# A change to a kernel

A Trainium2 kernel in raw Bass. Each change is traced through the code before it is run; then its result is given, and at the end why.

## The inputs

From the reference program:

~~~python
D_MODEL = 1024
BATCH = 1
SEQ = 256
DEPTH = 1
N_MEM = 256
GDN_HEADS = 4
GDN_DK = 128
GDN_DV = 128
GDN_CONV = 4
GDN_CHUNK = 64
DIFF_HEADS = 4
DIFF_DQK = 64
DIFF_DV = 2 * DIFF_DQK
Q_BLOCK = 128
XA_HEADS = 4
XA_DH = D_MODEL // XA_HEADS
N_EXPERTS = 32
TOP_K = 4
D_FF = D_MODEL
SWIGLU_ALPHA = 1.702
SWIGLU_LIMIT = 7.0
MOE_BLOCK = 128
LN_EPS = 1e-5
RMS_EPS = 1e-6
DEEPNORM_ALPHA = (2 * DEPTH) ** 0.25
DEEPNORM_BETA = (8 * DEPTH) ** -0.25
GDN_QK_W = GDN_HEADS * GDN_DK
GDN_V_W = GDN_HEADS * GDN_DV
DIFF_QK_W = DIFF_HEADS * 2 * DIFF_DQK
DIFF_V_W = DIFF_HEADS * DIFF_DV
MIX_WIDTH = GDN_V_W + DIFF_V_W
IN_SIZES = (GDN_QK_W, GDN_QK_W, GDN_V_W, GDN_V_W, GDN_HEADS, GDN_HEADS, DIFF_QK_W, DIFF_QK_W, DIFF_V_W)
IN_COLS = sum(IN_SIZES)
kernel_name = 'hybrid_gdn_diffattn_memxattn_moe_deepnorm'
~~~

The reference program's inputs, by name, type and shape:

~~~text
x: float32 [1, 256, 1024]
mem: float32 [1, 256, 1024]
w_in: float32 [1, 1024, 3592]
gdn_conv_w: float32 [1, 4, 1, 1536]
gdn_a_log: float32 [1, 4]
gdn_dt_bias: float32 [1, 4]
gdn_norm_w: float32 [1, 128]
diff_lq1: float32 [1, 64]
diff_lk1: float32 [1, 64]
diff_lq2: float32 [1, 64]
diff_lk2: float32 [1, 64]
diff_norm_w: float32 [1, 128]
w_out: float32 [1, 1024, 1024]
ln1_g: float32 [1, 1024]
ln1_b: float32 [1, 1024]
xa_wq: float32 [1, 1024, 1024]
xa_wk: float32 [1, 1024, 1024]
xa_wv: float32 [1, 1024, 1024]
xa_wo: float32 [1, 1024, 1024]
ln2_g: float32 [1, 1024]
ln2_b: float32 [1, 1024]
router_w: float32 [1, 1024, 32]
router_b: float32 [1, 32]
exp_w_gate: float32 [1, 32, 1024, 1024]
exp_b_gate: float32 [1, 32, 1024]
exp_w_up: float32 [1, 32, 1024, 1024]
exp_b_up: float32 [1, 32, 1024]
exp_w_down: float32 [1, 32, 1024, 1024]
exp_b_down: float32 [1, 32, 1024]
ln3_g: float32 [1, 1024]
ln3_b: float32 [1, 1024]
~~~

## The kernel

This version passes the check below. Parts that the changes do not touch are left out, as marked.

~~~python
from contextlib import ExitStack
import numpy as np
import concourse.bass as bass
from concourse import mybir
F32 = mybir.dt.float32
I32 = mybir.dt.int32
ALU = mybir.AluOpType
ACT = mybir.ActivationFunctionType
AX_X = mybir.AxisListType.X
P = 128
D_MODEL = 1024
SEQ = 256
TB = SEQ // P
KC = D_MODEL // P
HALF = D_MODEL // 2
# ... lines 16 to 28 left out
XA_SCALE = 256 ** -0.5
NEG = -3.0e38
N_EXPERTS = 32
# ... lines 32 to 38 stand in the diff
C_QK, C_VZ, C_BA, C_DQK, C_DV, IN_COLS = 0, 1024, 2048, 2056, 3080, 3592
K_ID, K_IOTA, K_UT, K_US, K_ONE, K_CM, K_SOLVE = 0, 128, 192, 320, 448, 576, 960
R_KEY, R_AT, R_KEYCOL, R_E, R_MINUS_E = 0, 32, 65, 66, 67
# ... lines 42 to 46 left out
K_END = K_RANK + N_RANK
def rank_at_position():
    heavy, light = list(range(FIRST_EXPERTS, 16)), list(range(16, N_EXPERTS))
# ... lines 50 to 59 stand in the diff
    c = np.arange(P)[None, :]
    out = np.zeros((P, K_END), np.float32)
    out[:, K_ID:K_ID + P] = r == c
# ... lines 63 to 81 left out
def unit_table():
# ... lines 83 to 92 left out
    u += [("WS", "D"), ("sc3_0", "D"), ("sc3_1", "D"), ("km2", "A"), ("aT2", "A"), ("O1", "A")]
    u += [("km3", "A"), ("aT3", "A"), ("vm0", "A"), ("OD0", "A"), ("OD1", "A"), ("vm1", "A")]
    u += [("mixT0", "A"), ("mixT1", "D"), ("mixT2", "A"), ("mixT3", "D")]
    u += [("h0", "D"), ("h1", "D"), ("h2", "D"), ("x1T0", "A"), ("x1T1", "A"), ("h3", "D"), ("x1T2", "A"), ("x1T3", "D")]
    u += [("xq0", "A"), ("xq1", "A"), ("xs0", "D"), ("xq2", "A"), ("xs1", "D"), ("xq3", "A"), ("xs2", "D")]
# ... lines 98 to 110 stand in the diff
    return UNIT_AT[name] % 8
def before_in_bank(name):
    return LAST_USE[name] if name in LAST_USE else UNITS[UNIT_AT[name] - 8][0]
def emptied(name):
    at = UNIT_AT[name]
# ... lines 116 to 125 left out
SLOTS = 6
G0, U0, G1, U1, D0, D1 = range(6)
ROLE_INPUT = ["exp_w_gate", "exp_w_up", "exp_w_gate", "exp_w_up", "exp_w_down", "exp_w_down"]
ROLE_FOLLOWS = [13, 14, 11, 12, 15, 16]
ROLE_RELEASES = [13, 13, 15, 15, 16, 17]
ROLE_SLOT = [i % SLOTS for i in ROLE_FOLLOWS]
GATE, UP, DOWN = range(3)
# ... lines 133 to 137 left out
SLOT_COLS = 4 * D_MODEL
ROLE_EARLIER = [sum(i % SLOTS == s for i in range(N_ATT)) for s in ROLE_SLOT]
def trunk_kernel(nc, d, out):
    ctx = ExitStack()
    with ctx:
        def sb(name, cols, dt=F32, rows=P):
            return ctx.enter_context(nc.sbuf_tensor(name, [rows, cols], dt))
        def sem(name):
            return ctx.enter_context(nc.semaphore(name))
# ... lines 147 to 156 left out
        main = sb("main", sum(cols for _, cols in main_cols))
        region, start = {}, {}
        for name, cols in main_cols:
            start[name] = sum(region[n].shape[1] for n in region)
            region[name] = main[:, start[name]:start[name] + cols]
        (ring, conv_out, sz, memT_mem, mem_mem, dqk, dv, lt_mem, km, vm, kv_mem, xT_mem, ln_mem, m1_mem, at_mem, x_sb,
         tail_mem, conv_in) = (region[n] for n, _ in main_cols)
        odd_slot = {G0: start["conv_out"], U0: start["dqk"], G1: start["memT_mem"], U1: start["km"],
                    D0: start["kv_mem"], D1: start["ln_mem"]}
        def weights_at(role, odd):
# ... lines 167 to 173 stand in the diff
        xT = xT_mem[:, :].rearrange("p (k t) -> p k t", k=KC)
        mem3 = mem_mem[:, :].rearrange("p (b n) -> p b n", b=TB)
        memT = memT_mem[:, :].rearrange("p (k t) -> p k t", k=KC)
        cin = conv_in[:, :].rearrange("p (c t) -> p c t", c=CONV_CHUNKS)
        cout = conv_out[:, :].rearrange("p (c t) -> p c t", c=CONV_CHUNKS)
        qn, kn, vT = cout[:, 0:4, :], cout[:, 4:8, :], cout[:, 8:12, :]
        def pairs(mem, at, n=PAIRS):
# ... lines 181 to 201 left out
        ident = kst[:, K_ID:K_ID + P]
        upper = kst[:, K_UT:K_UT + P]
        strict = kst[:, K_US:K_US + P]
        ones = kst[:, K_ONE:K_ONE + P]
        causal = kst[:, K_CM:K_CM + 3 * P]
        iota = kst[:, K_IOTA:K_IOTA + TABLE]
# ... lines 208 to 213 left out
        products = conv_out[:, 1024:1280]
        diag, diag_X, diag_XT = (conv_out[:, 256 * i:256 * (i + 1)].rearrange("p (g c) -> p g c", g=PAIRS) for i in (5, 6, 7))
        ln_g, ln_b = ln_mem[:, 0:D_MODEL], ln_mem[:, D_MODEL:2 * D_MODEL]
        ln3_at = weights_at(G0, False)
        ln3_g, ln3_b = ring[:, ln3_at:ln3_at + D_MODEL], ring[:, ln3_at + D_MODEL:ln3_at + 2 * D_MODEL]
        at = [0]
# ... lines 220 to 230 left out
        begs = take(8)
# ... lines 232 to 242 left out
        mv_fin = [mv, take(2)]
        rstd_fin = [rstd, take(1)]
# ... lines 245 to 248 left out
        nblk, cumc = take(2), take(2)
        filling, own_key, rank, position = (take(1)[0:N_EXPERTS, :] for _ in range(4))
# ... lines 251 to 255 left out
        M, G, pos = (take(64) for _ in range(3))
# ... lines 257 to 271 left out
        erow = conv_in[0:1, 576:576 + 2 * TABLE]
        keys, at_rank, through_position, at_position = (
            conv_in[0:N_EXPERTS, at:at + n] for at, n in ((704, 32), (736, 32), (768, 32), (800, 33)))
        block_steps = conv_in[0:N_EXPERTS, 840:840 + SEQ // CAP - 1]
        mg, mu = (conv_in[:, 256 * i:256 * (i + 1)].rearrange("p (j f s) -> p j f s", j=4, f=2) for i in (4, 5))
        router_w = conv_in[:, 2048:2048 + KC * N_EXPERTS]
        router_w3 = router_w.rearrange("p (k e) -> p k e", k=KC)
        biased_w3 = at_mem[:, 0:KC * N_EXPERTS].rearrange("p (k e) -> p k e", k=KC)
        router_sums = at_mem[:, 256:256 + 2 * N_EXPERTS]
        x2T = [mem.rearrange("p (k t) -> p k t", k=KC) for mem in (at_mem, m1_mem)]
# ... lines 282 to 285 left out
        gsel_rows = conv_in[:, 2816:3072].rearrange("p (b s) -> p b s", b=TB)
        y_sb = tail_mem[:, 0:512]
        ebias = tail_mem[:, 512:1024]
        hT = kst[:, K_UT:K_UT + 256].rearrange("p (j f s) -> p j f s", j=4, f=2)
        selw = kst[:, K_CM + P:K_CM + P + TB * CAP].rearrange("p (b s) -> p b s", b=TB)
# ... lines 291 to 296 stand in the diff
        def bank(name):
            return banks[bank_at(name)]
        acc = [[bank(f"acc{2 * b + h}") for h in range(2)] for b in range(TB)]
        gu_bank, xgT_bank = bank("xg0"), bank("xgT0")
        guT_bank = y_bank = bank("etab")
        xg_bank = gselT_bank = bank("cum")
        unit_filled = sem("unit_filled")
        act_emptied = sem("act_emptied")
        dve_emptied = sem("dve_emptied")
        ring_full = [sem(f"ring_full{s}") for s in range(SLOTS)]
        odd_full = [sem(f"odd_full{role}") for role in range(6)]
        even_pair = [sem(f"even_pair{i}") for i in range(3)]
        odd_pair = {i: sem(f"odd_pair{i}") for i in (UP, DOWN)}
# ... lines 310 to 316 left out
        ld_ln = sem("ld_ln")
        y_zero = sem("y_zero")
        alpha_ready = sem("alpha_ready")
# ... lines 320 to 322 left out
        gu0_used = sem("gu0_used")
# ... lines 324 to 342 left out
        a_ready = sem("a_ready")
        mix_ready = sem("mix_ready")
        ln_ready = sem("ln_ready")
# ... lines 346 to 352 stand in the diff
        tab_ready = sem("tab_ready")
        sel_ready = sem("sel_ready")
        gsel_ready = sem("gsel_ready")
        xg_done, xg_copied = sem("xg_done"), sem("xg_copied")
        xgT_done, xgT_ready = sem("xgT_done"), sem("xgT_ready")
        gu_done, gu_copied = sem("gu_done"), sem("gu_copied")
# ... lines 359 to 361 left out
        d0_used = sem("d0_used")
        last_down = [sem(f"last_down{i}") for i in range(2)]
        sum_done, mean_ready, square_done = sem("sum_done"), sem("mean_ready"), sem("square_done")
        y_done, y_copied = sem("y_done"), sem("y_copied")
# ... lines 366 to 368 left out
        def wait_emptied(eng, name):
            engine, count = emptied(name)
            eng.wait_ge(act_emptied if engine == "A" else dve_emptied, count)
        block = ctx.enter_context(nc.Block())
        @block.sync
        def _(sp):
            for h in range(2):
                sp.dma_start(x3[:, 0, h * HALF:(h + 1) * HALF], d["x"][0, 0:P, h * HALF:(h + 1) * HALF]).then_inc(ld_x[h], 16)
            for k in range(4):
                sp.dma_start(slots[0][:, k, :], d["w_in"][0, k * P:(k + 1) * P, C_QK:C_QK + 1024])\
                    .then_inc(ring_full[0] if k == 3 else ld_first[k], 16)
            def load_needed_later():
                sp.dma_start(kst[:, K_ID + P:N_CONST], d["consts"][:, K_ID + P:N_CONST]).then_inc(ld_const, 16)
                for i, name in enumerate(["diff_lq1", "diff_lk1", "diff_lq2", "diff_lk2"]):
                    sp.dma_start(lam_raw[:, 64 * i:64 * i + 64], d[name][0:1, :].partition_broadcast(P)).then_inc(ld_vec, 16)
                for dst, name in ((gnw, "gdn_norm_w"), (dnw, "diff_norm_w")):
                    sp.dma_start(dst, d[name][0:1, :].partition_broadcast(P)).then_inc(ld_vec, 16)
                sp.dma_start(ln_mem[:, 0:N_SOLVE], d["consts"][:, K_SOLVE:K_RANK]).then_inc(ld_lev, 16)
                sp.dma_start(mem3, d["mem"][0].rearrange("(b p) n -> p b n", p=P)).then_inc(ld_mem, 16)
                sp.dma_start(rb, d["router_b"][0:1, :].partition_broadcast(P)).then_inc(ld_rt, 16)
            for i, (name, col, cols, half) in enumerate(ATTENTION_LOADS):
# ... lines 390 to 393 left out
                if i >= SLOTS:
                    sp.wait_ge(ring_used, i - SLOTS + 1)
                src = d[name][0, :, col:col + cols].rearrange("(k p) n -> p k n", p=P)
                if half is None:
                    dst = slot_mem[i % SLOTS].rearrange("p (k n) -> p k n", k=KC)
                else:
                    dst, src = slots[i % SLOTS], src[:, 4 * half:4 * half + 4, :]
                sp.dma_start(dst, src).then_inc(ring_full[i % SLOTS], 16)
            def load_role(role, e, odd):
                w = d[ROLE_INPUT[role]][0].rearrange("e (p h j) n -> e h p (j n)", h=2, j=4)
                h = (0, 0, 1, 1, 0, 1)[role]
                at = weights_at(role, odd)
# ... lines 406 to 411 stand in the diff
                src = w[bass.ds(e, 1), :, :].rearrange("e p n -> p (e n)")
                sp.dma_start(main[:, at:at + 2 * SLOT_COLS], src).then_inc(odd_pair[pair] if odd else even_pair[pair], 16)
            def load_first(role):
                sp.wait_ge(ring_used, ROLE_RELEASES[role])
                load_role(role, 0, odd=False)
            sp.wait_ge(mix_ready, 4)
# ... lines 418 to 420 left out
            sp.wait_ge(unit_filled, UNIT_AT["xs3"] + 1)
            load_role(U0, 1, odd=True)
            load_first(G1)
            load_first(U1)
            sp.wait_ge(unit_filled, UNIT_AT["oT3"] + 1)
            load_role(G1, 1, odd=True)
            load_role(U1, 1, odd=True)
# ... lines 428 to 436 stand in the diff
                w = d["exp_w_down"][0].rearrange("e (p h i j) n -> e h p i (j n)", h=2, i=2, j=2)
                at = weights_at(D1, True)
                for i in range(2):
                    cols = slice(at + i * SLOT_COLS // 2, at + (i + 1) * SLOT_COLS // 2)
                    sp.dma_start(main[:, cols], w[bass.ds(e, 1), 1, :, i, :].rearrange("e p n -> p (e n)")).then_inc(last_down[i], 16)
            def expert_at(p, ahead):
                return sp.value_load(itab[0:1, bass.ds(p + (T_ORDER + ahead), 1)], min_val=0, max_val=N_EXPERTS - 1)
            def load_even(p, ahead):
                done = blocks_through(p, ahead - 2)
                e = expert_at(p, ahead)
                sp.wait_ge(gu_done, done)
                load_pair(GATE, e, odd=False)
                load_pair(UP, e, odd=False)
                sp.wait_ge(y_done, done)
                load_pair(DOWN, e, odd=False)
            def load_odd(p, ahead):
                done = blocks_through(p, ahead - 2)
                e = expert_at(p, ahead)
                sp.wait_ge(gu0_used, done)
                load_role(G0, e, odd=True)
                sp.wait_ge(gu_done, done)
                load_pair(UP, e, odd=True)
                load_role(G1, e, odd=True)
                sp.wait_ge(y_done, done)
                load_pair(DOWN, e, odd=True)
            def load_halves(p, ahead, odd, last=False):
                done = blocks_through(p, ahead - 2)
                e = expert_at(p, ahead)
                sp.wait_ge(gu0_used, done)
                load_role(G0, e, odd)
                load_role(U0, e, odd)
                sp.wait_ge(gu_done, done)
                load_role(G1, e, odd)
                load_role(U1, e, odd)
                sp.wait_ge(d0_used, done)
                load_role(D0, e, odd)
                sp.wait_ge(y_done, done)
                if last:
# ... lines 475 to 481 stand in the diff
                load_odd(pair * 2, 5)
            load_even(N_EXPERTS - 4, 2)
            load_halves(N_EXPERTS - 4, 3, odd=True, last=True)
            sp.wait_ge(gu0_used, blocks_through(N_EXPERTS - 2))
            sp.dma_start(ln3_g, d["ln3_g"][0:1, :].partition_broadcast(P)).then_inc(ld_ln, 16)
            sp.dma_start(ln3_b, d["ln3_b"][0:1, :].partition_broadcast(P)).then_inc(ld_ln, 16)
            for h in range(2):
                cols = slice(h * HALF, (h + 1) * HALF)
                sp.wait_ge(out_ready, h + 1)
                sp.dma_start(out[0, 0:P, cols], x3[:, 0, cols]).then_inc(out_stored, 16)
            sp.wait_ge(out_stored, 64)
        @block.gpsimd
        def _(pool):
# ... lines 495 to 509 left out
            pool.wait_ge(unit_filled, UNIT_AT["ktok1"] + 1)
# ... lines 511 to 525 left out
            pool.wait_ge(unit_filled, UNIT_AT["x1T3"] + 1)
            pool.wait_ge(ld_ln, 32)
            pool.tensor_tensor(x3[:, 1, :], x3[:, 1, :], ln_g, ALU.mult)
            pool.drain()
            pool.tensor_tensor(x3[:, 1, :], x3[:, 1, :], ln_b, ALU.add).then_inc(ln_ready, 1)
            root(6, rstd_fin[0])
            root(7, rstd_fin[1])
# ... lines 533 to 538 stand in the diff
                    elif position == N_EXPERTS - 1 and role == D1:
                        for i in range(2):
                            pool.wait_ge(last_down[i], 16)
                    else:
                        pool.wait_ge(odd_full[role], 16 if position == 1 else 32)
                pool.sem_inc(odd_pair[pair] if position % 2 else even_pair[pair], 16)
# ... lines 545 to 557 left out
        def _(act):
            act.dma_start(ident, d["consts"][:, K_ID:K_ID + P]).then_inc(ld_ident, 16)
            for h in range(2):
                act.dma_start(x3[:, 1, h * HALF:(h + 1) * HALF], d["x"][0, P:SEQ, h * HALF:(h + 1) * HALF]).then_inc(ld_x[2 + h], 16)
# ... lines 562 to 568 left out
            def load_gains(name):
                act.dma_start(ln_g, d[name + "_g"][0:1, :].partition_broadcast(P)).then_inc(ld_ln, 16)
                act.dma_start(ln_b, d[name + "_b"][0:1, :].partition_broadcast(P)).then_inc(ld_ln, 16)
            def filled(name):
                act.wait_ge(unit_filled, UNIT_AT[name] + 1)
                return bank(name)
            def empty(name, dst, src=None, func=ACT.Copy, **kw):
                ps = filled(name)
                act.activation(dst, ps[:, :] if src is None else src(ps), func, **kw).then_inc(act_emptied, 1)
# ... lines 578 to 718 left out
            act.wait_ge(ln_ready, 2)
# ... lines 720 to 722 left out
            for h in range(2):
                act.dma_start(y_sb[64 * h:64 * h + N_EXPERTS, :], d["exp_b_down"][0][:, h * HALF:(h + 1) * HALF]).then_inc(ld_bdown, 16)
# ... lines 725 to 734 left out
            empty_oT(1)
            empty_pT(3)
            empty_oT(2)
# ... lines 738 to 746 stand in the diff
            act.activation(expl, expl, ACT.Exp).then_inc(rt_exp, 1)
            empty("GT", gselT, lambda ps: ps[:, 0:256])
            def block_copies(n):
                act.wait_ge(gu_done, n + 1)
# ... lines 751 to 757 left out
                act.wait_ge(y_done, n + 1)
                act.activation(y_sb, y_bank[:, :], ACT.Copy).then_inc(y_copied, 1)
            act.wait_ge(tab_ready, 1)
            last_n = last_block_number(act)
            def last_copies():
                act.wait_ge(gselT_done, last_n + 2)
                act.activation(gselT, gselT_bank[:, 0:256], ACT.Copy).then_inc(gselT_ready, 1)
                act.wait_ge(gu_done, last_n + 1)
# ... lines 766 to 768 left out
                act.wait_ge(y_done, last_n + 1)
# ... lines 770 to 782 left out
            for h in range(2):
                cols = slice(h * HALF, (h + 1) * HALF)
                act.wait_ge(out_ready, h + 3)
                act.dma_start(out[0, P:SEQ, cols], x3[:, 1, cols]).then_inc(out_stored, 16)
        @block.tensor
        def _(pe):
            def begin(name):
                u = UNIT_AT[name]
                if u >= 8:
                    wait_emptied(pe, before_in_bank(name))
                return bank(name)
            def need(*names):
                for name in names:
                    wait_emptied(pe, name)
            def arrived(i):
                pe.wait_ge(ring_full[i % SLOTS], 16 * (i // SLOTS + 1))
# ... lines 799 to 821 left out
            def used_up(n, after):
                pe.wait_ge(unit_filled, UNIT_AT[after] + 1)
                pe.sem_inc(ring_used, n)
# ... lines 825 to 1037 left out
            def xq_part(i, b):
                w = through(13, 14)
                ps = bank(f"xq{i}")
                for j in range(2):
                    for k in range(KC):
# ... lines 1043 to 1048 stand in the diff
                for b in range(TB):
                    for j in range(2):
                        last = pe.matmul(ps[:, b * 256:(b + 1) * 256], dqk3[:, 2 * h + j, b * P:(b + 1) * P], km3[:, 2 * h + j, :],
                                         start=(j == 0), stop=(j == 1))
# ... lines 1053 to 1110 left out
            pe.matmul(begin("rw")[:, 0:2 * N_EXPERTS], ones, router_sums, start=True, stop=True).then_inc(unit_filled, 1)
# ... lines 1112 to 1123 left out
            wo_steps(begin("wo2"), 2, range(0, 8)).then_inc(unit_filled, 1)
# ... lines 1125 to 1128 left out
            wo_steps(begin("wo1"), 1, range(0, 8)).then_inc(unit_filled, 1)
            need("wo2")
            tokens_T("x2T", 2, x3)
            bank_wo3 = begin("wo3")
            wo_steps(bank_wo3, 3, range(0, 4))
            need("wo1")
            tokens_T("x2T", 1, x3)
# ... lines 1136 to 1192 stand in the diff
                pe.wait_ge(cnt_ready, 1)
                ps = begin("cum")
                pe.wait_ge(ld_rank, 16)
                pe.matmul(ps[0:32, 0:1], through_position, nblk[0:32, 0:1], start=True, stop=True)
                pe.matmul(ps[0:32, 1:2], at_position[:, 1:33], expert_id, start=True, stop=False)
                pe.matmul(ps[0:32, 1:2], at_position[:, 0:32], minus_id, start=False, stop=True)
                pe.matmul(ps[0:1, 32:64], nblk[0:32, 0:1], through_position, start=True, stop=True)
                pe.matmul(ps[0:1, 64:96], expert_id, at_position[:, 0:32], start=True, stop=True).then_inc(unit_filled, 1)
# ... lines 1201 to 1206 left out
            def block_table():
                pe.wait_ge(cnt_ready, 2)
                ps = begin("etab")
                pe.matmul(ps[0:1, 0:TABLE], ones[0:32, 0:1], emask, start=True, stop=True)
                pe.matmul(ps[0:1, TABLE:2 * TABLE], cumc[0:32, 1:2], emask, start=True, stop=True).then_inc(unit_filled, 1)
# ... lines 1212 to 1219 left out
            def work(n, p, odd, first=False, last_block=False):
                def arrived(role):
                    if first:
                        pe.wait_ge(ring_full[ROLE_SLOT[role]], 16 * (ROLE_EARLIER[role] + 1))
                    elif last_block:
                        if role in (G0, G1):
                            pe.wait_ge(odd_full[role], 8 * N_EXPERTS)
                        elif role != D1:
                            pe.wait_ge(odd_full[role], 32)
                    elif odd and role in (G0, G1):
                        pe.wait_ge(odd_full[role], p * 8 + 8)
                    elif role in (G0, U0, D0):
                        if odd:
                            pe.wait_ge(odd_pair[PAIR_OF[role]], p * 8 + 8)
                        else:
                            pe.wait_ge(even_pair[PAIR_OF[role]], p * 8 + 16)
                def row(role, j):
                    at = weights_at(role, odd) + j * D_MODEL
# ... lines 1238 to 1243 left out
                def gate_up(k):
                    for side, role in ((0, (G0, G1)[k // 4]), (1, (U0, U1)[k // 4])):
                        for f in range(2):
                            at = 64 * side + CAP * f
                            hidden = row(role, k % 4).rearrange("p (c g j) -> p g c j", g=2, j=4)[:, f, :, :]
                            last = pe.matmul(gu_bank[at:at + CAP, :], xg_chunk(k), hidden, start=(k == 0), stop=(k == KC - 1))
                    return last
                arrived(G0)
# ... lines 1252 to 1262 stand in the diff
                    scatter(0)
                    scatter(1)
                    next_gates()
                    stay_busy(xgT_bank, 8)
                arrived(G1)
                arrived(U1)
                for k in range(4, KC):
# ... lines 1270 to 1277 stand in the diff
                    pe.wait_ge(ld_bdown, 32)
                if not last_block:
                    pe.wait_ge(sel_ready, n + 2)
                    pe.wait_ge(gselT_ready, n + 1)
                    gather(xg_bank).then_inc(xg_done, 1)
# ... lines 1283 to 1294 left out
                def down(f, role):
                    arrived(role)
                    for pair in range(2):
                        if last_block and role == D1:
                            pe.wait_ge(last_down[pair], 16)
                        for h in range(2):
                            for odd_j in range(2):
                                at, j = 64 * h + CAP * odd_j, 2 * pair + odd_j
# ... lines 1303 to 1306 left out
                down(0, D0).then_inc(d0_used, 1)
                if not last_block:
                    next_gates()
                down(1, D1).then_inc(y_done, 1)
            need("xgT0")
            work(0, 0, odd=False, first=True)
            pe.wait_ge(tab_ready, 1)
# ... lines 1314 to 1329 left out
        def _(dve):
            tt, ts, stt = dve.tensor_tensor, dve.tensor_scalar, dve.scalar_tensor_tensor
            def filled(name):
                dve.wait_ge(unit_filled, UNIT_AT[name] + 1)
                return bank(name)
# ... lines 1335 to 1337 left out
            dve.reduce_sum(ba_pick, ident.rearrange("p (c n) -> p n c", c=4)[:, 0:8, :], AX_X).then_inc(ba_picked, 1)
            for i in (0, 2, 1, 3):
                dve.tensor_copy(xT[:, 4 * (i % 2):4 * (i % 2) + 4, (i // 2) * P:(i // 2 + 1) * P], as3(filled(f"xT{i}"), 4)).then_inc(dve_emptied, 1)
            dve.wait_ge(ba_parted, 1)
            dve.tensor_copy(ba_parts, bank("ba")[:, 0:SEQ]).then_inc(ba_copied, 1)
            ps = filled("ba")
            dve.tensor_copy(ba, ps[:, SEQ:SEQ + 16]).then_inc(dve_emptied, 1)
            dve.tensor_copy(columns, filled("columns")[:, 0:80]).then_inc(dve_emptied, 1)
# ... lines 1346 to 1353 left out
            stt(sp_b, sp_c, -1.0, sp_c, ALU.mult, ALU.max).then_inc(gate_step, 1)
# ... lines 1355 to 1367 left out
            dve.sem_inc(gate_step, 1)
# ... lines 1369 to 1497 left out
            ts(XT[0:64, :, 64:128], ps[0:64, :].rearrange("p (g s) -> p g s", g=PAIRS), -1.0, None, ALU.mult).then_inc(dve_emptied, 1)
# ... lines 1499 to 1503 left out
            def mean_square(i):
                part = rs16[:, 4 * i:4 * i + 4]
                ts(part, part, 1.0 / P, RMS_EPS, ALU.mult, ALU.add).then_inc(var_in, 1)
# ... lines 1507 to 1519 left out
            wait_emptied(dve, "U1")
            tt(vnew, u_sb[:, 4:8, :], ps, ALU.subtract).then_inc(vnew_ready, 1)
            dve.drain()
            dve.sem_inc(dve_emptied, 1)
# ... lines 1524 to 1540 left out
            def standardise(b):
# ... lines 1542 to 1545 left out
                ts(rstd, mv[:, 1:2], LN_EPS, None, ALU.add).then_inc(var_in, 1)
# ... lines 1547 to 1549 left out
            def residual(name, b, h, stats=bn3):
                part = x3[:, b, h * HALF:(h + 1) * HALF]
                stt(part, part, ALPHA, filled(name)[:, :], ALU.mult, ALU.add).then_inc(dve_emptied, 1)
                dve.drain()
                dve.bn_stats(stats[:, h, :], part)
            def empty_T(name, gains):
# ... lines 1556 to 1560 left out
                last.then_inc(dve_emptied, 1)
            for b in range(TB):
                dve.tensor_copy(xT[:, 4:8, b * P:(b + 1) * P], as3(filled(f"mixT{2 * b + 1}"), 4)).then_inc(dve_emptied, 1)
            for b in range(TB):
# ... lines 1565 to 1567 left out
                if b == 0:
                    dve.wait_ge(unit_filled, UNIT_AT["x1T1"] + 1)
                    dve.wait_ge(ld_ln, 32)
# ... lines 1571 to 1573 left out
                    tt(x3[:, 0, :], x3[:, 0, :], ln_b, ALU.add).then_inc(ln_ready, 1)
            empty_T("x1T3", (gcol1, bcol1))
            def cross_probs(h):
                dve.wait_ge(xsm_exp, 2 * h + 2)
                dve.sem_inc(dve_emptied, 1)
                dve.reciprocal(stat_r[:, 2 * h:2 * h + 2], stat_l[:, 2 * h:2 * h + 2])
                dve.drain()
                tt(xp[:, h, :, :], xp[:, h, :, :], row_b(stat_r[:, 2 * h:2 * h + 2], 2, 256), ALU.mult).then_inc(xp_ready, 1)
            for h in range(HEADS):
                if h > 0:
                    cross_probs(h - 1)
                ps = as3(filled(f"xs{h}"), 2)
                dve.reduce_max(stat_mx[:, 2 * h:2 * h + 2], ps, AX_X)
                dve.drain()
                ts(stat_nb[:, 2 * h:2 * h + 2], stat_mx[:, 2 * h:2 * h + 2], -XA_SCALE, None, ALU.mult).then_inc(xsm_in, 1)
# ... lines 1589 to 1594 stand in the diff
            tt(router_w3, router_w3, row_b(gcol2, KC, N_EXPERTS), ALU.mult)
            dve.drain()
            dve.reduce_sum(router_sums[:, 0:N_EXPERTS], router_w3.rearrange("p k e -> p e k"), AX_X)
            dve.reduce_sum(router_sums[:, N_EXPERTS:2 * N_EXPERTS], biased_w3.rearrange("p k e -> p e k"), AX_X)
            dve.drain()
            dve.sem_inc(rsum_ready, 1)
# ... lines 1601 to 1604 left out
            dve.sem_inc(dve_emptied, 1)
            bn_pair = [v.rearrange("p (a s) -> p a s", a=2) for v in bn_fin]
            l3, e3, M3, G3 = (v.rearrange("p (b n) -> p b n", b=2) for v in (logit, expl, M, G))
            def spread_of(b):
# ... lines 1609 to 1611 left out
                ts(rstd_fin[b], mv_fin[b][:, 1:2], LN_EPS, None, ALU.add).then_inc(var_in, 1)
            def choose(b):
                top = top8[:, 8 * b:8 * b + 8]
                stt(l3[:, b, :], filled(f"rt{b}")[:, 0:N_EXPERTS], rstd_fin[b], rb, ALU.mult, ALU.add).then_inc(dve_emptied, 1)
# ... lines 1616 to 1622 left out
                ts(M3[:, b, :], M3[:, b, :], NEG, None, ALU.is_equal).then_inc(chosen, 1)
# ... lines 1624 to 1626 left out
            spread_of(0)
            dve.wait_ge(ld_ln, 64)
            dve.wait_ge(var_out, 7)
# ... lines 1630 to 1654 stand in the diff
                    last = ts(selw[:, b, :], iota[:, 0:CAP], pos2[:, b, bass.ds(e, 1)], M2[:, b, bass.ds(e, 1)], ALU.is_equal, ALU.mult)
                last.then_inc(sel_ready, 1)
# ... lines 1657 to 1680 stand in the diff
            ts(through_position, iota[0:32, 0:32], position, None, ALU.is_ge)
            dve.drain()
            dve.sem_inc(cnt_ready, 1)
# ... lines 1684 to 1686 left out
            dve.sem_inc(rt_in, 1)
            ps = filled("cum")
            dve.tensor_copy(cumc[0:32, :], ps[0:32, 0:2])
            dve.tensor_copy(itab[0:1, T_CUM:T_CUM + 2 * N_EXPERTS], ps[0:1, 32:96])
            ts(itab[0:1, T_LAST:T_LAST + 1], ps[0:1, 63:64], 1.0, None, ALU.subtract)
            dve.drain()
# ... lines 1693 to 1704 stand in the diff
            dve.tensor_reduce(gsum, G3, AX_X, ALU.add)
            dve.drain()
            dve.reciprocal(gsum, gsum)
            dve.drain()
            dve.wait_ge(y_zero, 2)
            tt(gpad[:, :, :, 0:N_EXPERTS], G3.unsqueeze(2).broadcast_to([P, TB, 2, N_EXPERTS]),
               gsum.unsqueeze(2).unsqueeze(3).broadcast_to([P, TB, 2, N_EXPERTS]), ALU.mult).then_inc(route_ready, 1)
# ... lines 1712 to 1717 stand in the diff
                copy_gathered(xgT_bank).then_inc(xgT_ready, 1)
            last_n = last_block_number(dve)
            def block_vectors(n, e, last_block=False):
# ... lines 1721 to 1746 left out
                tt(hT, mu, hT, ALU.mult).then_inc(hT_ready, 1)
# ... lines 1748 to 1758 left out
            def centred(b, h, minus_mean):
                x, g, _ = halves(b, h)
                stt(x, acc[b][h][:, :], minus_mean, g, ALU.add, ALU.mult)
            def scaled(b, h):
                x, _, shift = halves(b, h)
                stt(x, x, rstd_fin[b], shift, ALU.mult, ALU.add).then_inc(out_ready, 1)
# ... lines 1765 to 1771 left out
            dve.wait_ge(ld_ln, 96)
# ... lines 1773 to 1776 left out
            ts(offset, offset, -1.0 / D_MODEL, None, ALU.mult).then_inc(mean_ready, 1)
# ... lines 1778 to 1785 left out
            ts(rstd_fin[1], rstd_fin[1], 1.0 / D_MODEL, LN_EPS, ALU.mult, ALU.add).then_inc(var_in, 1)
# ... lines 1787 to 1814 left out
~~~

## The check

Each version is built for the chip and then run in the instruction-level simulator with its race detector on. The run must end, and the outputs must be finite and agree with the reference within bounds. A version can fail by a data race, a semaphore race, a deadlock, NaN or inf, wrong values, a read of memory that it has not written, or a refusal by the build. The simulator fills memory that was never written with NaN and refuses most reads of bytes that still belong to an earlier tile. The race detector takes semaphore waits and drains, with what follows from them, as order. Queue order serves between TensorE's matmuls and transposes, except in the row-tile case below; on another engine it does not order a compute instruction's write after an earlier compute instruction's read, whatever the distance. It also counts as data races, when nothing orders them, two engines on one PSUM bank and 32-partition quadrant, reads included; two matmuls from different row tiles of one tiling mode into one bank and quadrant; and two Pool instructions in which different Q7 cores both read or both write the same 16 partitions, the cores being counted from each operand's start partition. A wait on an engine's compute instruction covers its earlier compute instructions. Most reads of SBUF or PSUM bytes last written under another tensor's name are refused, padding included.

## Change 1, to the kernel above

~~~diff
--- before.py
+++ after.py
@@ -32,7 +32,7 @@
 TOP_K = 4
 CAP = 32
 TABLE = 64
-FIRST_EXPERTS = 2
+FIRST_EXPERTS = 3
 MAX_BLOCKS = N_EXPERTS + SEQ * TOP_K // CAP
 SWIGLU_ALPHA = 1.702
 SWIGLU_LIMIT = 7.0
@@ -50,10 +50,10 @@
     last = light.pop()
     order = list(range(FIRST_EXPERTS))
     while heavy or light:
+        if heavy:
+            order.append(heavy.pop(0))
         if light:
             order.append(light.pop())
-        if heavy:
-            order.append(heavy.pop(0))
     return np.array(order + [last])
 def constants():
     r = np.arange(P)[:, None]
@@ -98,13 +98,13 @@
     u += [("xs3", "D"), ("vm2", "A"), ("bT", "A"), ("pT0", "A"), ("pT1", "A"), ("vm3", "A"), ("pT2", "A"), ("oT0", "A")]
     u += [("oT1", "A"), ("pT3", "A"), ("oT2", "A"), ("oT3", "A"), ("rw", "D")]
     u += [("wo0", "D"), ("wo2", "D"), ("x2T0", "A"), ("wo1", "D"), ("x2T2", "A"), ("x2T1", "A"), ("wo3", "D")]
-    u += [("rt0", "D"), ("x2T3", "A"), ("rt1", "D"), ("acc0", "kept"), ("pos", "D"), ("acc1", "kept"), ("xg0", "A")]
-    u += [("xgT0", "A"), ("cum", "D"), ("etab", "D"), ("acc2", "kept"), ("acc3", "kept"), ("GT", "A")]
+    u += [("rp0", "A"), ("x2T3", "A"), ("rt0", "D"), ("rp1", "A"), ("rt1", "D"), ("pos", "D"), ("counts", "D"), ("xg0", "A")]
+    u += [("xgT0", "A"), ("cum", "D"), ("etab", "D"), ("acc0", "kept"), ("acc1", "kept"), ("acc2", "kept"), ("acc3", "kept"), ("GT", "A")]
     return u
 UNITS = unit_table()
 UNIT_AT = {name: i for i, (name, _) in enumerate(UNITS)}
 N_UNITS = len(UNITS)
-LAST_USE = {"xgT0": "pos", "cum": "rt1", "etab": "x2T3", "GT": "etab", "acc2": "wo3", "acc3": "rt0"}
+LAST_USE = {"xgT0": "rp1", "cum": "counts", "etab": "pos", "GT": "etab", "acc0": "rp0", "acc1": "x2T3", "acc2": "rt0", "acc3": "rt1"}
 def bank_at(name):
     while name in LAST_USE:
         name = LAST_USE[name]
@@ -167,7 +167,7 @@
             return odd_slot[role] if odd else SLOT_AT[ROLE_SLOT[role]] * SLOT_COLS
         kst = sb("kst", N_CONST)
         small = sb("small", 704)
-        itab = sb("itab", 2 * TABLE + 2 * N_EXPERTS + 1, I32)
+        itab = sb("itab", 2 * TABLE + 2 * N_EXPERTS + 2, I32)
         slot_mem = [ring[:, SLOT_AT[s] * SLOT_COLS:(SLOT_AT[s] + 1) * SLOT_COLS] for s in range(SLOTS)]
         slots = [mem.rearrange("p (k n) -> p k n", k=4) for mem in slot_mem]
         x3 = x_sb[:, :].rearrange("p (b n) -> p b n", b=TB)
@@ -291,6 +291,10 @@
         alpha_eye = kst[:, K_CM:K_CM + P]
         bias_raw = m1_mem[0:2 * N_EXPERTS, :].rearrange("p (c j) -> p j c", j=KC)
         T_P, T_E, T_CUM, T_ORDER, T_LAST = 0, TABLE, 2 * TABLE, 2 * TABLE + N_EXPERTS, 2 * TABLE + 2 * N_EXPERTS
+        T_FIRST = T_LAST + 1
+        router_parts = conv_in[:, 256:512].rearrange("p (b t) -> p b t", b=TB)
+        router_pick = conv_in[:, 3072:3072 + N_EXPERTS]
+        spread_weight = begs[:, 0:1]
         def last_block_number(eng):
             return eng.value_load(itab[0:1, T_LAST:T_LAST + 1], min_val=N_EXPERTS - 1, max_val=MAX_BLOCKS - 1)
         banks = [ctx.enter_context(nc.psum_tensor(f"bank{i}", [P, 512], F32)) for i in range(8)]
@@ -346,7 +350,11 @@
         xsm_in, xsm_exp, xp_ready = sem("xsm_in"), sem("xsm_exp"), sem("xp_ready")
         rt_in, rt_exp = sem("rt_in"), sem("rt_exp")
         rsum_ready, chosen = sem("rsum_ready"), sem("chosen")
-        order_ready = sem("order_ready")
+        order_ready, first_ready = sem("order_ready"), sem("first_ready")
+        pick_ready, centred_ready = sem("pick_ready"), sem("centred_ready")
+        rows_used = sem("rows_used")
+        ld_d1 = [sem(f"ld_d1_{i}") for i in range(2)]
+        ld_refill = [sem(f"ld_refill{i}") for i in range(2)]
         x2T3_first = sem("x2T3_first")
         route_ready = sem("route_ready")
         cnt_ready = sem("cnt_ready")
@@ -406,6 +414,13 @@
                 dst = main[:, at:at + SLOT_COLS]
                 src = w[bass.ds(e, 1), h, :, :].rearrange("e p n -> p (e n)")
                 sp.dma_start(dst, src).then_inc(odd_full[role] if odd else ring_full[ROLE_SLOT[role]], 16)
+            def load_rows(role, e, odd, first, n, arrived):
+                w = d[ROLE_INPUT[role]][0].rearrange("e (p h j) n -> e h p (j n)", h=2, j=4)
+                h = (0, 0, 1, 1, 0, 1)[role]
+                cols = slice(first * D_MODEL, (first + n) * D_MODEL)
+                at = weights_at(role, odd) + first * D_MODEL
+                src = w[bass.ds(e, 1), h, :, cols].rearrange("e p n -> p (e n)")
+                sp.dma_start(main[:, at:at + n * D_MODEL], src).then_inc(arrived, 16)
             def load_pair(pair, e, odd):
                 w = d[ROLE_INPUT[PAIR_ROLES[pair][0]]][0].rearrange("e (p j) n -> e p (j n)", j=KC)
                 at = weights_at(PAIR_ROLES[pair][0], odd)
@@ -428,9 +443,12 @@
             load_role(D0, 1, odd=True)
             load_first(D0)
             load_first(D1)
-            sp.wait_ge(ln_ready, 5)
-            load_role(D1, 1, odd=True)
-            sp.wait_ge(order_ready, 1)
+            sp.wait_ge(unit_filled, UNIT_AT["rp1"] + 1)
+            load_rows(D1, 1, True, 2, 2, ld_d1[0])
+            sp.wait_ge(centred_ready, 3)
+            load_rows(D1, 1, True, 0, 1, ld_d1[1])
+            sp.wait_ge(ln_ready, 4)
+            load_rows(D1, 1, True, 1, 1, odd_full[D1])
             def blocks_through(p, ahead=0):
                 return sp.value_load(itab[0:1, bass.ds(p + (T_CUM + ahead), 1)], min_val=1, max_val=MAX_BLOCKS)
             def load_last_down(e):
@@ -475,7 +493,25 @@
                     load_last_down(e)
                 else:
                     load_role(D1, e, odd)
-            load_halves(0, 2, odd=False)
+            def refill_first():
+                sp.wait_ge(first_ready, 1)
+                done = sp.value_load(itab[0:1, T_FIRST:T_FIRST + 1], min_val=1, max_val=SEQ // CAP)
+                e = FIRST_EXPERTS - 1
+                sp.wait_ge(rows_used, done)
+                for i, role in enumerate((G0, U0)):
+                    load_rows(role, e, False, 0, 2, ld_refill[i])
+                sp.wait_ge(gu0_used, done)
+                for role in (G0, U0):
+                    load_rows(role, e, False, 2, 2, ring_full[ROLE_SLOT[role]])
+                sp.wait_ge(gu_done, done)
+                load_role(G1, e, odd=False)
+                load_role(U1, e, odd=False)
+                sp.wait_ge(d0_used, done)
+                load_role(D0, e, odd=False)
+                sp.wait_ge(y_done, done)
+                load_role(D1, e, odd=False)
+            refill_first()
+            sp.wait_ge(order_ready, 1)
             load_odd(0, 3)
             with sp.Fori(0, N_EXPERTS // 2 - 3) as pair:
                 load_even(pair * 2, 4)
@@ -533,6 +569,11 @@
             pool.sem_inc(y_copied, 1)
             pool.sem_inc(gselT_ready, 1)
             def pass_on(pair, position):
+                if position == 1 and pair == DOWN:
+                    pool.wait_ge(ld_d1[0], 16)
+                    pool.wait_ge(ld_d1[1], 16)
+                if position == 2 and pair != DOWN:
+                    pool.wait_ge(ld_refill[pair], 16)
                 for role in PAIR_ROLES[pair]:
                     if position % 2 == 0:
                         pool.wait_ge(ring_full[ROLE_SLOT[role]], 16 * (ROLE_EARLIER[role] + 1 + position // 2))
@@ -738,9 +779,11 @@
             empty_oT(3)
             for i in (0, 2, 1):
                 empty(f"x2T{i}", x2T[i // 2][:, 4 * (i % 2):4 * (i % 2) + 4, :], as3(4))
+            empty("rp0", router_parts[:, 0, :], lambda ps: ps[:, 0:P])
             ps = filled("x2T3")
             act.activation(x2T[1][:, 4:6, :], ps[:, 0:256].rearrange("p (k t) -> p k t", k=2), ACT.Copy).then_inc(x2T3_first, 1)
             act.activation(x2T[1][:, 6:8, :], ps[:, 256:512].rearrange("p (k t) -> p k t", k=2), ACT.Copy).then_inc(act_emptied, 1)
+            empty("rp1", router_parts[:, 1, :], lambda ps: ps[:, 0:P])
             empty("xg0", xg_sb, lambda ps: ps[:, 0:256])
             empty("xgT0", xgT, lambda ps: ps[:, 0:256].rearrange("p (v h u s) -> p v h u s", v=2, h=2, u=2))
             act.wait_ge(rt_in, 1)
@@ -1043,6 +1086,15 @@
                         last = pe.matmul(ps[:, j * SEQ + b * P:j * SEQ + (b + 1) * P], w(k)[:, (2 * i + j) * P:(2 * i + j + 1) * P],
                                          xT[:, k, b * P:(b + 1) * P], start=(k == 0), stop=(k == KC - 1))
                 return last
+            def stay_busy(ps, products):
+                for _ in range(products):
+                    pe.matmul(ps[:, 0:P], ident, ident, start=True, stop=True)
+            def gathered_shift(ps):
+                quarters = ln_b[0:1, :].rearrange("p (c h u v) -> p h u c v", h=2, u=2, v=2)
+                for h in range(2):
+                    for u in range(2):
+                        at = 64 * h + CAP * u
+                        pe.matmul(ps[at:at + CAP, 0:256], ones[0:1, 0:CAP], quarters[:, h, u, :, :], start=True, stop=False)
             def cross_scores(h):
                 need(f"xq{h}")
                 ps = begin(f"xs{h}")
@@ -1136,57 +1188,66 @@
             wo_steps(bank_wo3, 3, range(4, 8)).then_inc(unit_filled, 1)
             def route(ps, b, steps):
                 for k in steps:
-                    last = pe.matmul(ps[:, 0:N_EXPERTS], x2T[b][:, k, :], router_w3[:, k, :], start=(k == 0), stop=(k == KC - 1))
+                    c = k % 4
+                    last = pe.matmul(ps[32 * c:32 * c + 32, 0:P], router_w3[:, k, :], x2T[b][:, k, :], start=(k < 4), stop=(k >= 4))
                 return last
+            def logits(b):
+                need(f"rp{b}")
+                pe.matmul(begin(f"rt{b}")[:, 0:N_EXPERTS], router_parts[:, b, :], router_pick,
+                          start=True, stop=True).then_inc(unit_filled, 1)
             def begin_sum(i):
                 pe.matmul(begin(f"acc{i}")[:, :], alpha_eye, x3[:, i // 2, (i % 2) * HALF:(i % 2 + 1) * HALF],
                           start=True, stop=False).then_inc(unit_filled, 1)
             need("rw", "x2T1")
-            route(begin("rt0"), 0, range(0, 8)).then_inc(unit_filled, 1)
+            route(begin("rp0"), 0, range(0, 8)).then_inc(unit_filled, 1)
             used_up(1, "wo3")
+            bank_rp1 = begin("rp1")
+            need("x2T2")
+            route(bank_rp1, 1, range(0, 4))
             need("wo3")
             tokens_T("x2T", 3, x3)
-            ps = begin("rt1")
-            need("x2T2")
-            route(ps, 1, range(0, 4))
+            pe.wait_ge(pick_ready, 1)
+            logits(0)
+            stay_busy(begin("rt1"), 2)
             pe.wait_ge(x2T3_first, 1)
-            route(ps, 1, range(4, 6))
+            route(bank_rp1, 1, range(4, 6))
             need("x2T3")
-            route(ps, 1, range(6, 8)).then_inc(unit_filled, 1)
-            pe.wait_ge(alpha_ready, 1)
-            pe.wait_ge(ln_ready, 3)
-            begin_sum(0)
+            route(bank_rp1, 1, range(6, 8)).then_inc(unit_filled, 1)
+            stay_busy(bank("rt1"), 2)
+            logits(1)
+            bank_xg0 = begin("xg0")
+            pe.wait_ge(ld_ln, 64)
+            gathered_shift(bank_xg0)
+            stay_busy(begin("xgT0"), 2)
             pe.wait_ge(chosen, 1)
             ps = begin("pos")
             pe.matmul(ps[:, 0:32], strict, M[:, 0:32], start=True, stop=True)
             pe.matmul(ps[:, 32:64], ones, M[:, 0:32], start=True, stop=False)
             pe.wait_ge(chosen, 2)
-            pe.matmul(ps[:, 32:64], strict, M[:, 32:64], start=False, stop=True)
+            pe.matmul(ps[:, 32:64], strict, M[:, 32:64], start=False, stop=True).then_inc(unit_filled, 1)
+            ps = begin("counts")
             pe.matmul(ps[0:32, 64:65], M[:, 0:32], ones[:, 0:1], start=True, stop=False)
             pe.matmul(ps[0:32, 64:65], M[:, 32:64], ones[:, 0:1], start=False, stop=True)
             pe.matmul(ps[0:32, 96:128], ones[:, 0:32], M[:, 0:32], start=True, stop=False)
             pe.matmul(ps[0:32, 96:128], ones[:, 0:32], M[:, 32:64], start=False, stop=True).then_inc(unit_filled, 1)
-            begin_sum(1)
-            def stay_busy(ps, products):
-                for _ in range(products):
-                    pe.matmul(ps[:, 0:P], ident, ident, start=True, stop=True)
-            def gather(ps, normalised=None):
+            stay_busy(bank("xgT0"), 3)
+            def gather(ps, first=False):
                 for b in range(TB):
-                    if b == 1 and normalised:
-                        pe.wait_ge(ln_ready, normalised)
+                    if first:
+                        pe.wait_ge(centred_ready, 1 + 2 * b)
                     quarters = x3[:, b, :].rearrange("p (c h u v) -> p h u c v", h=2, u=2, v=2)
                     for h in range(2):
                         for u in range(2):
                             at = 64 * h + CAP * u
                             last = pe.matmul(ps[at:at + CAP, 0:256], selw[:, b, :], quarters[:, h, u, :, :],
-                                             start=(b == 0), stop=(b == 1))
+                                             start=(b == 0 and not first), stop=(b == 1))
                 return last
             def gathered_T(ps):
                 for v in range(2):
                     last = pe.transpose(ps[:, v * P:(v + 1) * P], xg_sb.rearrange("p (c v) -> p v c", v=2)[:, v, :], ident)
                 return last
             pe.wait_ge(sel_ready, 1)
-            gather(begin("xg0"), 5).then_inc(unit_filled, 1)
+            gather(bank_xg0, first=True).then_inc(unit_filled, 1)
             need("xg0")
             gathered_T(begin("xgT0")).then_inc(unit_filled, 1)
             def block_counts():
@@ -1252,11 +1313,11 @@
                 arrived(U0)
                 for k in range(4):
                     last = gate_up(k)
-                    if first and k == 0:
-                        block_counts()
+                    if k == 1:
+                        last.then_inc(rows_used, 1)
                 last.then_inc(gu0_used, 1)
                 if first:
-                    block_table()
+                    block_counts()
                 if last_block:
                     pe.wait_ge(y_copied, n + 1)
                     pe.wait_ge(gselT_ready, n + 1)
@@ -1270,8 +1331,11 @@
                     last = gate_up(k)
                 last.then_inc(gu_done, 1)
                 if first:
-                    begin_sum(2)
-                    begin_sum(3)
+                    block_table()
+                    pe.wait_ge(alpha_ready, 1)
+                    pe.wait_ge(ln_ready, 4)
+                    for i in range(4):
+                        begin_sum(i)
                     gates_T()
                     need("cum", "etab", "GT")
                     pe.sem_inc(gselT_done, 1)
@@ -1589,6 +1653,7 @@
             cross_probs(HEADS - 1)
             dve.wait_ge(ln_ready, 2)
             ts(alpha_eye, ident, ALPHA, None, ALU.mult).then_inc(alpha_ready, 1)
+            dve.reduce_sum(router_pick, ident.rearrange("p (c n) -> p n c", c=4), AX_X).then_inc(pick_ready, 1)
             dve.wait_ge(ld_rt, 32)
             tt(biased_w3, router_w3, row_b(bcol2, KC, N_EXPERTS), ALU.mult)
             dve.drain()
@@ -1630,25 +1695,22 @@
             dve.wait_ge(unit_filled, UNIT_AT["x2T1"] + 1)
             stt(x3[:, 0, :], x3[:, 0, :], mv_fin[0][:, 0:1], ln_g, ALU.subtract, ALU.mult)
             dve.drain()
-            stt(x3[:, 0, :], x3[:, 0, :], rstd_fin[0], ln_b, ALU.mult, ALU.add).then_inc(ln_ready, 1)
+            ts(x3[:, 0, :], x3[:, 0, :], rstd_fin[0], None, ALU.mult).then_inc(centred_ready, 1)
             residual("wo3", 1, 1, bn_pair[1])
             spread_of(1)
             choose(0)
-            def normalise_half(h):
+            def centre_half(h):
                 cols = slice(h * HALF, (h + 1) * HALF)
-                stt(x3[:, 1, cols], x3[:, 1, cols], mv_fin[1][:, 0:1], ln_g[:, cols], ALU.subtract, ALU.mult)
-            def finish_half(h):
-                cols = slice(h * HALF, (h + 1) * HALF)
-                stt(x3[:, 1, cols], x3[:, 1, cols], rstd_fin[1], ln_b[:, cols], ALU.mult, ALU.add).then_inc(ln_ready, 1)
-            dve.wait_ge(unit_filled, UNIT_AT["x2T3"] + 1)
-            normalise_half(0)
+                stt(x3[:, 1, cols], x3[:, 1, cols], mv_fin[1][:, 0:1], ln_g[:, cols], ALU.subtract, ALU.mult).then_inc(centred_ready, 1)
             dve.wait_ge(var_out, 8)
             choose(1)
-            normalise_half(1)
+            dve.wait_ge(unit_filled, UNIT_AT["x2T3"] + 1)
+            centre_half(0)
+            dve.wait_ge(chosen, 2)
+            ts(spread_weight, M3[:, 1, 0:1], rstd_fin[1], None, ALU.mult)
+            centre_half(1)
+            dve.drain()
             ps = filled("pos")
-            counts_ps = ps
-            dve.tensor_copy(pos, ps[:, 0:64])
-            dve.drain()
             M2, pos2, G2 = M3, pos.rearrange("p (b n) -> p b n", b=2), G3
             def select(e):
                 for b in range(TB):
@@ -1657,24 +1719,37 @@
                 dve.drain()
                 for b in range(TB):
                     ts(pos2[:, b, bass.ds(e, 1)], pos2[:, b, bass.ds(e, 1)], float(CAP), None, ALU.subtract)
-            select(0)
-            finish_half(0)
-            finish_half(1)
+            ts(selw[:, 0, :], iota[:, 0:CAP], ps[:, 0:1], M2[:, 0, 0:1], ALU.is_equal, ALU.mult)
+            ts(selw[:, 1, :], iota[:, 0:CAP], ps[:, 32:33], spread_weight, ALU.is_equal, ALU.mult).then_inc(sel_ready, 1)
+            counts_ps = filled("counts")
+            ts(filling, counts_ps[0:32, 64:65], 1.0 / CAP, None, ALU.mult)
+            dve.tensor_copy(pos, ps[:, 0:64]).then_inc(dve_emptied, 1)
+            dve.drain()
+            ts(block_steps, iota[0:32, 1:SEQ // CAP], filling, None, ALU.is_lt)
+            for b in range(TB):
+                ts(pos2[:, b, 0:1], pos2[:, b, 0:1], float(CAP), None, ALU.subtract)
+            dve.drain()
+            dve.reduce_sum(nblk[0:32, 0:1], block_steps, AX_X)
+            dve.drain()
+            ts(nblk[0:32, 0:1], nblk[0:32, 0:1], 1.0, None, ALU.add)
+            dve.drain()
+            dve.tensor_copy(itab[0:1, T_FIRST:T_FIRST + 1], nblk[0:1, 0:1])
+            dve.drain()
+            dve.sem_inc(first_ready, 1)
+            dve.wait_ge(unit_filled, UNIT_AT["xg0"] + 1)
+            tt(x3[:, 0, :], x3[:, 0, :], ln_b, ALU.add).then_inc(ln_ready, 1)
+            stt(x3[:, 1, :], x3[:, 1, :], rstd_fin[1], ln_b, ALU.mult, ALU.add).then_inc(ln_ready, 1)
             dve.wait_ge(ld_rank, 16)
             stt(keys, counts_ps[0:32, 96:128], 64.0, key_row, ALU.mult, ALU.add)
             stt(own_key, counts_ps[0:32, 64:65], 64.0, key_col, ALU.mult, ALU.add)
-            ts(filling, counts_ps[0:32, 64:65], 1.0 / CAP, None, ALU.mult)
             dve.drain()
             dve.sem_inc(dve_emptied, 1)
             ts(keys, keys, own_key, None, ALU.is_gt)
-            ts(block_steps, iota[0:32, 1:SEQ // CAP], filling, None, ALU.is_lt)
             dve.drain()
             dve.reduce_sum(rank, keys, AX_X)
-            dve.reduce_sum(nblk[0:32, 0:1], block_steps, AX_X)
             dve.drain()
             stt(at_rank, rank_at[:, 0:32], rank, iota[0:32, 0:32], ALU.is_equal, ALU.mult)
             ts(at_position, rank_at, rank, None, ALU.is_equal)
-            ts(nblk[0:32, 0:1], nblk[0:32, 0:1], 1.0, None, ALU.add)
             dve.drain()
             dve.reduce_sum(position, at_rank, AX_X)
             dve.drain()
@@ -1693,12 +1768,6 @@
             dve.sem_inc(dve_emptied, 1)
             dve.sem_inc(order_ready, 1)
             ts(emask, iota[0:32, :], cumc[0:32, 0:1], None, ALU.is_ge).then_inc(cnt_ready, 1)
-            ps = filled("etab")
-            ts(erow, ps[0:1, 0:2 * TABLE], float(N_EXPERTS - 1), None, ALU.min).then_inc(dve_emptied, 1)
-            dve.drain()
-            dve.tensor_copy(itab[0:1, T_P:T_P + 2 * TABLE], erow)
-            dve.drain()
-            dve.sem_inc(tab_ready, 1)
             dve.wait_ge(rt_exp, 1)
             tt(G, expl, M, ALU.mult)
             dve.drain()
@@ -1712,6 +1781,12 @@
             dve.drain()
             tt(G3, G3, gsum.unsqueeze(2).broadcast_to([P, 2, 32]), ALU.mult)
             dve.drain()
+            ps = filled("etab")
+            ts(erow, ps[0:1, 0:2 * TABLE], float(N_EXPERTS - 1), None, ALU.min).then_inc(dve_emptied, 1)
+            dve.drain()
+            dve.tensor_copy(itab[0:1, T_P:T_P + 2 * TABLE], erow)
+            dve.drain()
+            dve.sem_inc(tab_ready, 1)
             def copy_gathered(ps):
                 return dve.tensor_copy(xgT, ps[:, 0:256].rearrange("p (v h u s) -> p v h u s", v=2, h=2, u=2))
             def copy_xgT():
~~~

### Trace

1. Hunks in order.
 - `FIRST_EXPERTS` goes 2 to 3; the rank order takes heavy before light.
 - - The unit table gains `rp0`, `rp1`, `counts`; `acc0` and `acc1` move after `etab`; `LAST_USE` (banks) is rewritten.
 - `itab` gains one cell, `T_FIRST`. Views: `router_parts` (conv_in 256:512), `router_pick` (3072:3104), `spread_weight` (`begs` column 0).
 - Semaphores: `first_ready`, `pick_ready`, `centred_ready`, `rows_used`, `ld_d1`, `ld_refill`.
 - SP: `load_rows`; D1 of expert 1 in three parts; `refill_first` replaces `load_halves(0, 2)`.
 - Pool: extra waits in `pass_on`.
 - ACT: empties of `rp0`, `rp1`.
 - PE: `stay_busy` moved, `gathered_shift`, column-tiled `route`, `logits`, split pos/counts, later accumulators and tables.
 - DVE: `router_pick`, centred rows, direct selection, early expert-0 count, later `tab_ready`.

2. Banks. Let rp0 have index r. Then x2T3 r+1, rt0 r+2, rp1 r+3, rt1 r+4, pos r+5, counts r+6, xg0 r+7. `LAST_USE` gives xgT0 r+3, cum r+6, etab and GT r+5, acc0 r, acc1 r+1, acc2 r+2, acc3 r+4. The working banks (xg0, xgT0, etab, cum) and four accumulators are eight distinct banks. Eight back from rp1 is x2T0, from rt1 wo1, from pos x2T2, from counts x2T1, from xg0 wo3. These closed slots are the ones `begin` waits for.

3. Do fill and empty orders follow the table? PE fills rp0, x2T3, rt0, rp1, rt1, pos, counts, xg0, xgT0, cum, etab, acc0..3, GT: identical. ACT empties x2T0, x2T2, x2T1, rp0, x2T3, rp1, xg0, xgT0, GT: identical. DVE empties wo3, rt0, rt1, pos (`tensor_copy(pos...)`), counts (after `own_key` and a drain), cum, etab: identical. No count slips.

4. Router arithmetic. k=0..3 start in quadrants 0..3, and k=4..7 add to the same quadrants. The Trainium skill (PSUM) says `first_mm` clears only the written quadrants of the bank, so four groups coexist. All use the same rows of the array. `router_pick[p,n]` sums `ident[p,32c+n]` over c, one where p mod 32 = n; `router_parts` as stationary and this as moving give [128 tokens, 32 experts], the sum of four parts. `pick_ready` precedes `logits(0)`; `need("rp{b}")` covers the parts. rp1 is split 0..3, 4..5, 6..7, waiting x2T2, `x2T3_first`, x2T3. Complete.

5. Busy products. Do they hit a bank being read? The rt1 bank is entered after wo1 is emptied; its real product comes later and starts afresh, and DVE waits for filled rt1. The xgT0 bank is rp1's, and `logits(1)` has already needed rp1. ACT reads xgT0 only after its real fill. No collision.

6. The shifted gather. `gathered_shift` has K=1: stationary `ones[0:1,0:32]`, moving 128×2 = 256 elements, output 32 partitions per quadrant, start=True. The gather then uses start=False in all four quadrants, and no other start enters that bank. Block 0 gives Σ sel·centred + ln_b. For b=0 the rows already hold rstd; for b=1 `spread_weight` = M·rstd enters selw. The sum is the normalised token. Unfilled slots hold ln_b, finite. PE waits `centred_ready` 1 and 3; increments are b=0 (1), half 0 (2), half 1 (3). `ld_ln` 64 precedes the ln_b read.

7. Does the raw x3 get overwritten too soon? b=0 is rewritten after x2T1 is filled, b=1 after x2T3. The final ln_b additions wait for filled xg0. Later gathers wait for `sel_ready` n+2, which follows them on DVE. Accumulator seeds wait `ln_ready` 4: two old increments plus the two new. Are same-engine reads fresh? A drain stands between `stt` and `ts` of b=0; `dve.drain()` follows `spread_weight`; `chosen` 2 covers M. Drains separate the centring from the later x3 reads.

8. Selection operands: `ps[:, 0:1]` and `ps[:, 32:33]` are PSUM pointer scalars in fp32 with an SBUF tensor input. The skill does not count pointer scalars against the one PSUM input. Columns 0 and 32 are expert 0 for b=0 and 1. The pos copy is drained before CAP is subtracted. PE writes counts in another bank, so this read does not collide.

9. Expert-0 count: filling, drain, block_steps, drain, sum, drain, +1, drain, copy to T_FIRST, drain, `first_ready`. Index 2·64+2·32+1 = 193 in a table of 194 cells. `nblk[0]` is expert 0's block count, 1..8. The block_steps write now precedes the `ld_rank` wait. Its columns 840:847 are apart from the printed work columns; the DMA's destination is left out and no printed line puts it there.

10. D1 at odd position: base `ln_mem`, whose first 2048 columns are ln_g and ln_b. Rows 2..3 fall beyond them, over m1_mem and what follows; the sizes are left out, but the x2T views there are last read by route, and the load waits for rp1. Row 0 is ln_g, last read by `centre_half(1)`, covered by `centred_ready` 3. Row 1 is ln_b: PE's read precedes xg0 filled, DVE waits on that, then `ln_ready` 4 releases SP. Rows 2+2, 0+1, 1+1 cover four. Pool waits both `ld_d1` and `odd_full` before passing the pair on.

11. Refill of position 2. With one expert-0 block, done=1: after k=1, `rows_used`=1 frees rows 0..1 of G0 and U0; `gu0_used`=1 frees rows 2..3. With done=3 the third block's increments free them. The increments are placed in every block, middle or last, and only the refill waits on `rows_used`. Pool waits `ld_refill` 0 for GATE and 1 for UP, then ring_full at its second value. G1, U1, D0, D1 wait gu_done, d0_used, y_done. Expert 2 must be position 2: order begins 0,1,2, length 3+13+15+1 = 32. The key constants are left out.

12. Deadlock? SP in the refill needs PE to finish expert 0. Those blocks need first weights, all issued earlier, plus DVE tables. DVE's route step needs rt_exp; ACT reaches it after xgT0 and rt_in. PE's block_table follows `cnt_ready` 2; DVE gives that before waiting for etab. `gates_T` waits route_ready and etab emptied, and DVE supplies both without PE's GT. SP's wait `ln_ready` 4 needs only xg0. The chain is acyclic; `order_ready` is awaited only afterwards.

13. Reused columns. router_pick ends at 3104; if conv_in is 12 chunks of 259 it has 3108. That width, and the other tenants of 256:512 and `begs`, are in left-out lines. If xg_sb or xgT lies at 256:512, ACT writes it only after `logits(1)` has filled rt1 and PE has gone on, so it is ordered. Likewise any use of selw for block 0's gate is not printed.

14. Weighing. No printed line gives a fault. The riskiest access is the DMA over ln_b while PE and DVE still use it; `sp.wait_ge(ln_ready, 4)`, behind DVE's wait for xg0, closes it. The residual risk lies in hidden tenants of conv_in and hidden constants. The forecast is a pass.

Verdict before the run: it passes the check (chance of passing: 80 in 100).

### Result

The version passed the check.

## Why change 1 passed

A near version failed with a data race:

~~~text
RaceCondition: Single-core race (core 0)
READ(small) without proper synchronization with prior op WRITE(small) which is DVE instruction #321, but this READ is only synchronized with DVE instructions through #320.
Prior Instruction I-2916 : DVE TensorScalarPtr out=[dt.float32@small_set+485:[[704, 128], [1, 32]]] in=[dt.float32@small_set+485:[[704, 128], [1, 32]], -300000000000000000000000000000000000000] op0=AluOpType.is_equal reverse0=False op1=AluOpType.bypass reverse1=False apply_transpose=False is_tensor_scalar_addr=False is_scalar_tensor_tensor=False is_tensor_tensor_scan=False negate_second_output=False  update:S[chosen]++1
[cut]
~~~

From that version to this one:

~~~diff
--- before.py
+++ after.py
@@ -1707,6 +1707,8 @@
             dve.wait_ge(unit_filled, UNIT_AT["x2T3"] + 1)
             centre_half(0)
+            dve.wait_ge(chosen, 2)
             ts(spread_weight, M3[:, 1, 0:1], rstd_fin[1], None, ALU.mult)
             centre_half(1)
+            dve.drain()
             ps = filled("pos")
             M2, pos2, G2 = M3, pos.rearrange("p (b n) -> p b n", b=2), G3
~~~

The easiest place to break was the new DVE read of the mask. `choose(1)` ends with `ts(M3[:, b, :], M3[:, b, :], NEG, None, ALU.is_equal).then_inc(chosen, 1)`. Soon after, on the same engine, `ts(spread_weight, M3[:, 1, 0:1], rstd_fin[1], None, ALU.mult)` reads it. The wait for `x2T3` and `centre_half(0)` between them do not cover that write. `dve.wait_ge(chosen, 2)` does, since each `choose` adds one.

The near version lacks that wait. Its message names the 32-column `is_equal` write on `small` with `update:S[chosen]++1`, and a READ synchronised only through DVE #320, not #321. The reader is cut off, but the `spread_weight` line is the only printed DVE read of the finished mask between that write and `filled("pos")`, and the added wait stands directly before it. Before the change, the printed DVE reads of the finished mask came after `filled("pos")`, behind PE's own wait for `chosen` 2.

The second added line, `dve.drain()`, orders `spread_weight` before `selw[:, 1, :]` uses it as a scalar. `filled("pos")` would not: PE fills `pos` after waiting only for `chosen` 2, which precedes that write. The message does not show this second race; the wait without the drain was not run.

The deciding rule is the check's: waits and drains give order. The Trainium skill says DVE's pipeline flush does not make a same-engine read after write safe, but also that one intervening op removed the staleness measured, so the near version's effect on a chip is unclear.

The trace in hindsight. The forecast was right. Step 7 decided it: "`chosen` 2 covers M" and "`dve.drain()` follows `spread_weight`" are the two lines that separate this version from the failing one. Recounted: eight distinct banks, `T_FIRST` at 193 of 194 cells, 3+13+15+1 = 32 positions. Step 14 named the DMA over `ln_b` as the riskiest access; its wait does hold, but the run shows trouble at the M read instead. Steps 9, 10 and 13 rested on left-out lines: the rank DMA's destination, the size of `ln_mem`, and a guessed `conv_in` width with its other tenants. The pass settles those doubts for the simulator, though not the guessed width itself.

To carry over. When a change adds an early same-engine DVE read of a value formerly read only after another engine's reply, check for a wait or drain covering its write, and another covering the new result before its own use as a scalar.
